# A change to a kernel

A Trainium2 kernel in raw Bass. Each change is traced through the code before it is run; then its result is given, and at the end why.

## The inputs

From the reference program:

~~~python
D_MODEL = 1024
BATCH = 1
SEQ = 256
DEPTH = 2
CHUNK = 64
EPS = 1e-6
SGU_BLOCK = 128
SGU_GROUPS = 8
SGU_WIDTH = D_MODEL // 2
SGU_GDIM = SGU_WIDTH // SGU_GROUPS
GDN_HEADS = 4
GDN_DK = 128
GDN_DV = 128
GDN_CONV = 4
GDN_QK = GDN_HEADS * GDN_DK
GDN_V = GDN_HEADS * GDN_DV
CONV_CH = 2 * GDN_QK + GDN_V
IN_EVEN = 2 * SGU_WIDTH + CONV_CH + GDN_V + 2 * GDN_HEADS
SPLITS_EVEN = (SGU_WIDTH, 2 * SGU_WIDTH, 2 * SGU_WIDTH + CONV_CH,
               2 * SGU_WIDTH + CONV_CH + GDN_V, 2 * SGU_WIDTH + CONV_CH + GDN_V + GDN_HEADS)
MIX_EVEN = SGU_WIDTH + GDN_V
SB_HEADS = 16
SB_DIM = D_MODEL // SB_HEADS
SB_BLOCK = 128
D_FF = 2816
N_EXPERTS = 8
TOP_K = 2
N_EVEN = (DEPTH + 1) // 2
N_ODD = DEPTH // 2
kernel_name = 'hybrid_sgu_gdn_stickbreak_moe_trunk'
~~~

The reference program's inputs, by name, type and shape:

~~~text
x: float32 [1, 256, 1024]
e_norm1: float32 [1, 1024]
e_w_in: float32 [1, 1024, 3080]
e_sgu_ln_g: float32 [1, 512]
e_sgu_ln_b: float32 [1, 512]
e_sgu_w: float32 [1, 8, 128, 128]
e_sgu_b: float32 [1, 8, 128]
e_conv_w: float32 [1, 4, 1536]
e_a_log: float32 [1, 4]
e_dt_bias: float32 [1, 4]
e_o_norm: float32 [1, 128]
e_w_out: float32 [1, 1024, 1024]
e_norm2: float32 [1, 1024]
e_ffn_w1: float32 [1, 1024, 2816]
e_ffn_w3: float32 [1, 1024, 2816]
e_ffn_w2: float32 [1, 2816, 1024]
o_norm1: float32 [1, 1024]
o_w_qkv: float32 [1, 1024, 3072]
o_w_out: float32 [1, 1024, 1024]
o_norm2: float32 [1, 1024]
o_router: float32 [1, 1024, 8]
o_moe_w1: float32 [1, 8, 1024, 2816]
o_moe_w3: float32 [1, 8, 1024, 2816]
o_moe_w2: float32 [1, 8, 2816, 1024]
final_norm: float32 [1024]
~~~

## The kernel

This version passes the check below. Parts that the changes do not touch are left out, as marked.

~~~python
import math
from collections import namedtuple
from contextlib import ExitStack
import concourse.bass as bass
from concourse import mybir
F32 = mybir.dt.float32
F32R = mybir.dt.float32r
I32 = mybir.dt.int32
ALU = mybir.AluOpType
ACT = mybir.ActivationFunctionType
# ... lines 11 to 17 stand in the diff
          o_w_out, o_norm2, o_router, o_moe_w1, o_moe_w3, o_moe_w2, final_norm, out):
    SEQ, D = x.shape[1], x.shape[2]
    TILES, DC = SEQ // P, D // P
# ... lines 21 to 23 left out
    H = e_a_log.shape[1]
# ... lines 25 to 27 left out
    CH = 64
    NCH = SEQ // CH
    U = H * TILES
    SB_H, SB_D = 16, 64
    FF = e_ffn_w1.shape[2]
    FC = FF // P
    NE = o_router.shape[2]
    CW = 256
    SLOTS, SMALL = P, 64
# ... lines 37 to 42 left out
    R_EVEN, RING, SPLITS = 5, 11, 3
    N_IN, N_OUT, N_QKV = 12, D // CW, 3 * D // CW
    N_QK = 2 * D // CW
    FG = FF // CW
# ... lines 47 to 49 left out
    A_WO = A_QKV + N_QKV
    A_MOE = A_WO + N_OUT
    assert PER % RING == 0 and PER % SPLITS == 0 and FG == 11
    HC = DC // 2
# ... lines 54 to 57 left out
    ITEM = {at_up(g, half): ("up", g, half) for g in range(FG) for half in range(2)}
# ... lines 59 to 72 left out
    HALF, HB = FF // 2, FC // 2
    UP_COLS = ((0, 512), (512, 512), (1024, HALF - 1024))
    def big(q):
        return q % 2 == 0
    PHASE = [(q, a) for q in range(NE) for a in range(2 if big(q) else 1)]
    PHASES = len(PHASE)
    LAST = [max(n for n in range(PHASES) if PHASE[n][0] == q) for q in range(NE)]
    WORK = [("up", 0), ("up", 1)]
# ... lines 81 to 101 stand in the diff
                n_raw += 1
# ... lines 103 to 133 stand in the diff
    ARRIVE_ON = [RING + k for k in range(ARRIVE - RING)] + sorted(range(RING), key=lambda s: dense_last[s])
    def arrive_sem(v):
        return ARRIVE_ON[v % ARRIVE]
    def arrive_base(k):
        return 0 if k >= RING else 32 * sum(slot_of(m) == k for m in range(A_MOE))
# ... lines 139 to 154 stand in the diff
            return e_w_in[0], w_in_cols[i]
        if i < A_FFN:
# ... lines 157 to 160 left out
    with ExitStack() as ctx:
        def sb(name, shape, dt=F32, stack=ctx):
            return stack.enter_context(nc.sbuf_tensor(name, shape, dt))
        def sem(name):
            return ctx.enter_context(nc.semaphore(name))
        PIECE = DC * CW
# ... lines 167 to 170 left out
        x_hi = sb("x_hi", [P, DC, SEQ], F32R)
        x_lo = sb("x_lo", [P, DC, SEQ], F32R)
# ... lines 173 to 183 stand in the diff
        level = sb("level", [P, LEVELS, P])
        iota = sb("iota", [P, P])
# ... lines 186 to 188 left out
        ba = sb("ba", [P, TILES, 2 * H])
# ... lines 190 to 197 stand in the diff
        mv = sb("mv", [P, TILES, 2])
# ... lines 199 to 229 left out
        def in_ring(lo, n):
            if lo < ARENAS[0][1]:
                return arena_a[:, lo:lo + n]
            return arena_c[:, lo - ARENAS[1][0]:lo - ARENAS[1][0] + n]
# ... lines 234 to 252 left out
        def over(start):
            at = [start]
            def put(name, shape, dt=F32):
                t = nc.alloc_sbuf_tensor_at(name, shape, dt, offset=at[0])
                at[0] += -(-4 * math.prod(shape[1:]) // 32) * 32
                return t
            return put, at
        put, end = over(level_at)
        sel_p = put("sel_p", [P, TILES, SLOTS])
        sel_w = put("sel_w", [P, TILES, SLOTS])
        back = put("back", [SLOTS, TILES, P])
        assert end[0] <= level_at + 4 * LEVELS * P
        y_exp = over(gain_at + 4 * D)[0]("y_exp", [SLOTS, D])
        put, end = over(x_at)
        xg_hi = put("xg_hi", [P, DC, SLOTS], F32R)
        xg_lo = put("xg_lo", [P, DC, SLOTS], F32R)
        u_act = put("u_act", [P, HALF])
        xg_raw = put("xg_raw", [P, DC, SMALL])
        assert end[0] <= gain_at
        put, end = over(odd_at)
        m_hi = [put(f"m_hi{k}", [P, HB, P], F32R) for k in range(2)]
        m_lo = [put(f"m_lo{k}", [P, HB, P], F32R) for k in range(2)]
        assert end[0] <= nc.sbuf_usable_end
        m_raw = [over(odd_at + 4 * HALF * k)[0](f"m_raw{k}", [P, HB, P]) for k in range(2)]
# ... lines 277 to 288 stand in the diff
        R7 = NE - 1
        rank4 = y_exp[:, 0:4 * R7 * R7].rearrange("p (k a b) -> p k a b", k=4, a=R7)
# ... lines 291 to 298 left out
        ps = ctx.enter_context(nc.psum_tensor("ps", [P, 8, 512], F32))
# ... lines 300 to 305 left out
        ring_in = [sem(f"ring_in{i}") for i in range(ARRIVE)]
        hi_done, lo_done, piece_used = sem("hi_done"), sem("lo_done"), sem("piece_used")
# ... lines 308 to 335 left out
        silu_done, act_ready, hT_done, hTh_ready, hTl_ready = (
            sem(n) for n in ("silu_done", "act_ready", "hT_done", "hTh_ready", "hTl_ready"))
# ... lines 338 to 344 left out
        prep_col, prep_done, gather_done, back_done, xgh_ready, xgl_ready, back_ready = (
            sem(n) for n in ("prep_col", "prep_done", "gather_done", "back_done", "xgh_ready", "xgl_ready", "back_ready"))
        y_act, y_vec, scat_done, scat_added = sem("y_act"), sem("y_vec"), sem("scat_done"), sem("scat_added")
        raw_used, gated_done, order_ready = sem("raw_used"), sem("gated_done"), sem("order_ready")
        out_ready, out_sem = sem("out_ready"), sem("out_sem")
        block = ctx.enter_context(nc.Block())
        PARTS = len(UP_COLS)
        ACT0, TURN0 = TILES * FG, FG
# ... lines 353 to 362 left out
        def turn_blocks(b):
# ... lines 364 to 370 stand in the diff
                p = STEPS[v - 1]
                if LAST[p.q] == p.n:
                    return p.q
            return None
        def used(eng, i, n=None):
            eng.wait_ge(piece_used, i + 1 if n is None else n * PER + (i + 1))
        def count(n, per, c):
            return c if n is None else n * per + c
        def product(pe, o, a_hi, a_lo, b_hi, b_lo, first, last):
            pe.matmul(o, a_hi, b_hi, start=first, stop=False)
            pe.matmul(o, a_hi, b_lo, start=False, stop=False)
            return pe.matmul(o, a_lo, b_hi, start=False, stop=last)
        @block.sync
        def _(sp):
# ... lines 385 to 408 left out
            for i in range(A_MOE):
# ... lines 410 to 414 left out
                if A_FFN <= i < A_QKV:
                    for m, w, rows, cs in item_sources(i - A_FFN, e_ffn_w1, e_ffn_w3, e_ffn_w2):
                        src = w[0, rows, cs]
                        if ITEM[i - A_FFN][0] == "up":
                            src = src.rearrange("(c p) n -> p c n", p=P)
# ... lines 420 to 426 stand in the diff
                    waited[0] = units
# ... lines 428 to 451 stand in the diff
                    for m, w, rows, cs in item_sources(p, o_moe_w1, o_moe_w3, o_moe_w2):
                        src = w[0][bass.ds(e, 1), rows, cs]
                        if ITEM[p][0] == "up":
                            src = src.rearrange("e (c p) n -> p (e c) n", p=P)
# ... lines 456 to 554 left out
        def _(act):
# ... lines 556 to 576 left out
            def split_hi(i, n=None):
                if n is None:
# ... lines 579 to 581 left out
                    slot = slots[i]
                else:
                    slot, turn = (i - A_ITEM) % RING, (i - A_ITEM) // RING
# ... lines 585 to 595 stand in the diff
            split_hi(1)
            act.wait_ge(ld_ba, 16)
            act.activation(ba_hi[:, :, :], w_ba[:, :, :], ACT.Copy).then_inc(bah_ready, 1)
# ... lines 599 to 776 left out
            head_hi(SB_H // 2 - 1)
# ... lines 778 to 787 stand in the diff
            def gathered(q):
                for b in range(2):
# ... lines 790 to 800 stand in the diff
                    act.wait_ge(hT_done, TURN0 + PARTS * n)
                for b, (c0, w) in enumerate(UP_COLS):
                    act.activation(u_act[:, c0:c0 + w], ps[:, b, 0:w], ACT.Silu).then_inc(silu_done, 1)
            def turned_hi(n, parts=range(PARTS)):
                for b in parts:
# ... lines 806 to 842 stand in the diff
                act.activation(y_exp[:, 512:D], ps[0:SLOTS, 1, :], ACT.Copy).then_inc(y_act, 1)
            def evac_xg(k):
                for b in range(2):
                    act.wait_ge(gather_done, k * 2 + (2 * NE + b + 1))
                    act.activation(x_hi[:, 4 * b:4 * b + 4, 0:SLOTS], ps[:, 6 + b, :].rearrange("p (c n) -> p c n", c=4),
                                   ACT.Copy).then_inc(xgh_ready, 1)
# ... lines 849 to 854 stand in the diff
                    evac_xg(it)
                    ffn(1, A_ITEM, ACT1, TURN1, 0, it, ALL_PARTS, {PER - 1: lambda: evac_y(it)})
# ... lines 857 to 859 left out
        def _(pe):
# ... lines 861 to 1221 left out
            def turn_up(n, parts=range(PARTS)):
                pe.wait_ge(act_ready, ACT0 + PARTS * (n + 1))
                for b in parts:
                    if n == 0 and b == 2:
                        pe.wait_ge(hTl_ready, TURN0 + 1)
# ... lines 1227 to 1314 stand in the diff
                    pe.wait_ge(hTl_ready, TURN0 + PARTS * (n + 1))
                    if st.q and (n == 0 or PHASE[n - 1][0] != st.q):
                        pe.wait_ge(y_act, st.q)
# ... lines 1318 to 1343 stand in the diff
                pe.wait_ge(prep_done, k * 2 + 2 * (NE + 1))
                pe.wait_ge(xgl_ready, k * 2 + 2 * NE)
# ... lines 1346 to 1379 left out
        def _(vec):
# ... lines 1381 to 1390 left out
            def norm(k, last=False, between=None):
# ... lines 1392 to 1398 left out
                if not last:
                    for b in range(4):
                        vec.wait_ge(xh_ready, 4 * k + b + 1)
                        cs = slice(2 * b, 2 * b + 2)
                        tt(x_lo[:, cs, :], ps[:, b, :].rearrange("p (c n) -> p c n", c=2), x_hi[:, cs, :].bitcast(F32),
                           ALU.subtract).then_inc(xl_ready, 1)
            def split_lo(i, n=None):
                vec.wait_ge(hi_done, count(n, PER, i + 1))
# ... lines 1407 to 1416 stand in the diff
                for k in range(KCONV - 1):
# ... lines 1418 to 1651 left out
            head_out(SB_H // 2 - 1)
# ... lines 1653 to 1660 stand in the diff
            vec.tensor_copy(logits_T, ps[0:NE, 6, 0:SEQ]).then_inc(lgT_ready, 1)
# ... lines 1662 to 1690 left out
            def places(q, source=nat):
                n = SLOTS if big(q) else SMALL
                for t in range(TILES):
                    ts(sel_p[:, t, 0:n], iota[:, 0:n], source[:, t, q:q + 1], source[:, 2 + t, q:q + 1], ALU.is_equal,
                       ALU.mult).then_inc(prep_done, 1)
            def places_gated(q, source=nat):
                n = SLOTS if big(q) else SMALL
                slot = iota[:, 0:n].unsqueeze(1).to_broadcast([P, SLOTS // n, n])
                for t in range(TILES):
                    ts(sel_w[:, t, :].rearrange("p (a n) -> p a n", n=n), slot, source[:, t, q:q + 1], source[:, 4 + t, q:q + 1],
                       ALU.is_equal, ALU.mult).then_inc(gated_done, 1)
# ... lines 1702 to 1709 left out
            for t in range(TILES):
# ... lines 1711 to 1719 stand in the diff
                e_of = iota[:, 0:R7].unsqueeze(2).to_broadcast([P, R7, R7])
                tt(rank4[:, 0], theirs, own_c, ALU.is_gt)
                tt(rank4[:, 1], theirs, own_c, ALU.is_equal)
# ... lines 1723 to 1733 stand in the diff
                after(vec.tensor_copy(tab[:, :, 0:1], nat[:, :, 0:1]))
                vec.tensor_copy(order_i[0:1, :], tab[0:1, 6, 0:NE]).then_inc(order_ready, 1)
            def list_items():
# ... lines 1737 to 1753 left out
            def gathered(q):
                for b in range(2):
                    vec.wait_ge(xgh_ready, 2 * q + b + 1)
                    src = ps[:, gather_bank(q, b), :]
                    if big(q):
# ... lines 1759 to 1766 stand in the diff
                    tt(u_act[:, c0:c0 + w], u_act[:, c0:c0 + w], ps[:, 3 + b, 0:w], ALU.mult).then_inc(act_ready, 1)
            def turned_lo(n, parts=range(PARTS)):
                for b in parts:
                    vec.wait_ge(hTh_ready, TURN0 + PARTS * n + b + 1)
                    blocks = turn_blocks(b)
# ... lines 1772 to 1837 stand in the diff
                vec.tensor_copy(col6[:, :, :, :], table[:, :, :, bass.ds(k, 1)]).then_inc(prep_col, 1)
                vec.wait_ge(prep_col, it + 1)
# ... lines 1840 to 1881 left out
def kernel(**inputs):
# ... lines 1883 to 1888 left out
    for name in _INS:
        a = _np.ascontiguousarray(inputs[name])
        arrays[f"in_{name}_dram"] = a
        args.append(nc.dram_tensor(f"in_{name}_dram", a.shape, _mybir.dt.from_np(a.dtype), kind="ExternalInput").ap())
    for i, (shape, dtype) in enumerate(_OUTS):
        dt = _mybir.dt.from_np(_np.dtype(dtype))
        args.append(nc.dram_tensor(f"out_{i}_dram", shape, dt, kind="ExternalOutput").ap())
# ... lines 1896 to 1899 left out
~~~

## The check

Each version is built for the chip and then run in the instruction-level simulator with its race detector on. The run must end, and the outputs must be finite and agree with the reference within bounds. A version can fail by a data race, a semaphore race, a deadlock, NaN or inf, wrong values, a read of memory that it has not written, or a refusal by the build. The simulator fills memory that was never written with NaN and refuses most reads of bytes that still belong to an earlier tile. The race detector takes semaphore waits and drains, with what follows from them, as order. Queue order serves between TensorE's matmuls and transposes, except in the row-tile case below; on another engine it does not order a compute instruction's write after an earlier compute instruction's read, whatever the distance. It also counts as data races, when nothing orders them, two engines on one PSUM bank and 32-partition quadrant, reads included; two matmuls from different row tiles of one tiling mode into one bank and quadrant; and two Pool instructions in which different Q7 cores both read or both write the same 16 partitions, the cores being counted from each operand's start partition. A wait on an engine's compute instruction covers its earlier compute instructions. Most reads of SBUF or PSUM bytes last written under another tensor's name are refused, padding included.

## Change 1, to the kernel above

~~~diff
--- before.py
+++ after.py
@@ -11,7 +11,8 @@
 AX = mybir.AxisListType
 P = 128
 EPS = 1e-6
-Step = namedtuple("Step", "kind n q a j hook part size big at ends")
+Step = namedtuple("Step", "kind n q a j part size big at ends pieces")
+Piece = namedtuple("Piece", "kind q a part size big last")
 EXP_LN = "natural_log_exp_and_others"
 def trunk(nc, x, e_norm1, e_w_in, e_sgu_ln_g, e_sgu_ln_b, e_sgu_w, e_sgu_b, e_conv_w, e_a_log,
           e_dt_bias, e_o_norm, e_w_out, e_norm2, e_ffn_w1, e_ffn_w3, e_ffn_w2, o_norm1, o_w_qkv,
@@ -81,21 +82,30 @@
     for n in range(2, PHASES):
         WORK += [("down", n - 2), ("up", n)]
     WORK += [("down", PHASES - 2), ("down", PHASES - 1)]
-    STEPS, n_big, n_raw = [], 0, 0
+    STEPS, PIECES, n_big, n_raw = [], [], 0, 0
+    def new_piece(*what):
+        PIECES.append(Piece(*what, None))
+        return len(PIECES) - 1
     for kind, n in WORK:
         q, a = PHASE[n]
+        todo = []
         if kind == "up":
-            todo = [Step(kind, n, q, a, j, None, (j // 2, j % 2), HALF if big(q) else FF, big(q), 0, False) for j in range(2 * DC)]
+            for j in range(2 * DC):
+                part, halves = (j // 2, j % 2), (a,) if big(q) else (0, 1)
+                on = [(new_piece(kind, q, half, part, HALF, big(q)), 0) for half in halves]
+                todo.append(Step(kind, n, q, a, j, part, HALF, big(q), 0, False, on))
         else:
-            todo = []
-            for half in ((a,) if big(q) else (0, 1)):
-                for j in range(0, HB, 2):
-                    at = len(todo)
-                    hook = at if big(q) else at // 2 if at % 2 == 0 else None
-                    todo.append(Step(kind, n, q, half, at, hook, (j, min(2, HB - j)), min(2, HB - j) * D, big(q), 0, False))
+            for half in (a,) if big(q) else (0, 1):
+                for j in range(HB):
+                    if j % 2 == 0:
+                        v = new_piece(kind, q, half, (j, min(2, HB - j)), min(2, HB - j) * D, big(q))
+                    todo.append(Step(kind, n, q, half, len(todo), j, D, big(q), 0, False, [(v, (j % 2) * D)]))
         todo[-1] = todo[-1]._replace(ends=True)
         for st in todo:
-            STEPS.append(st._replace(at=n_big if big(q) else n_raw))
+            at = n_big if big(q) else n_raw
+            STEPS.append(st._replace(at=at))
+            for v, _ in st.pieces:
+                PIECES[v] = PIECES[v]._replace(last=at)
             if big(q):
                 n_big += 1
             else:
@@ -103,31 +113,33 @@
     A_ITEM = A_MOE + n_big
     ARENAS = ((0, R_EVEN * DC * CW), (R_EVEN * DC * CW, RING * DC * CW))
     ARRIVE = 18
+    def claim(taken, lo, hi, mark):
+        over = [x for x in taken if x[0] < hi and lo < x[1]]
+        left = [x for x in taken if not (x[0] < hi and lo < x[1])]
+        for x in over:
+            if x[0] < lo:
+                left.append((x[0], lo, x[2]))
+            if hi < x[1]:
+                left.append((hi, x[1], x[2]))
+        taken[:] = left + [(lo, hi, mark)]
+        return [x[2] for x in over]
     def place_pieces():
         dense_end = {}
         for i in range(A_MOE):
             dense_end[slot_of(i)] = i
-        taken = [(slot * DC * CW, (slot + 1) * DC * CW, "unit", i) for slot, i in dense_end.items()]
+        taken = [(slot * DC * CW, (slot + 1) * DC * CW, (True, i)) for slot, i in dense_end.items()]
         at = slot_of(A_MOE) * DC * CW
         arena = 0 if at < ARENAS[0][1] else 1
         where = []
-        for st in STEPS:
-            if at + st.size > ARENAS[arena][1]:
+        for pc in PIECES:
+            if at + pc.size > ARENAS[arena][1]:
                 arena = 1 - arena
                 at = ARENAS[arena][0]
-            lo, hi = at, at + st.size
-            over = [x for x in taken if x[0] < hi and lo < x[1]]
-            taken = [x for x in taken if not (x[0] < hi and lo < x[1])]
-            for x in over:
-                if x[0] < lo:
-                    taken.append((x[0], lo, x[2], x[3]))
-                if hi < x[1]:
-                    taken.append((hi, x[1], x[2], x[3]))
-            units = max([x[3] + 1 for x in over if x[2] == "unit"], default=0)
-            raws = max([x[3] + 1 for x in over if x[2] == "raw"], default=0)
-            taken.append((lo, hi, "unit", A_MOE + st.at) if st.big else (lo, hi, "raw", st.at))
-            where.append((lo, units, raws))
-            at = hi
+            old = claim(taken, at, at + pc.size, (pc.big, (A_MOE if pc.big else 0) + pc.last))
+            units = max([i + 1 for unit, i in old if unit], default=0)
+            raws = max([i + 1 for unit, i in old if not unit], default=0)
+            where.append((at, units, raws))
+            at += pc.size
         return where
     WHERE = place_pieces()
     dense_last = {s: max(i for i in range(A_MOE) if slot_of(i) == s) for s in range(RING)}
@@ -139,16 +151,38 @@
     def arrive_count(v):
         return arrive_base(arrive_sem(v)) + 16 * (v // ARRIVE + 1)
     def arrive_end(k):
-        return arrive_base(k) + 16 * sum(arrive_sem(v) == k for v in range(len(STEPS)))
+        return arrive_base(k) + 16 * sum(arrive_sem(v) == k for v in range(len(PIECES)))
     seen_units = seen_raws = 0
-    for v, st in enumerate(STEPS):
+    for v, pc in enumerate(PIECES):
         seen_units, seen_raws = max(seen_units, WHERE[v][1]), max(seen_raws, WHERE[v][2])
         if v < ARRIVE:
             k = arrive_sem(v)
             assert k >= RING or seen_units > dense_last[k]
         else:
-            old = STEPS[v - ARRIVE]
-            assert (seen_units > A_MOE + old.at) if old.big else (seen_raws > old.at)
+            old = PIECES[v - ARRIVE]
+            assert (seen_units > A_MOE + old.last) if old.big else (seen_raws > old.last)
+    SPLIT_ROOM = SPLITS * DC * CW
+    def place_units():
+        taken = [((i % SPLITS) * DC * CW, (i % SPLITS + 1) * DC * CW, i) for i in range(A_MOE - SPLITS, A_MOE)]
+        at, spot, behind = (A_MOE % SPLITS) * DC * CW, {}, {}
+        raws_needed = [raws for _, _, raws in WHERE]
+        raw_step = [s for s, st in enumerate(STEPS) if not st.big]
+        step_of = {A_MOE + st.at: s for s, st in enumerate(STEPS) if st.big}
+        for s, st in enumerate(STEPS):
+            if not st.big:
+                continue
+            if at + st.size > SPLIT_ROOM:
+                at = 0
+            last = max(claim(taken, at, at + st.size, A_MOE + st.at))
+            spot[st.at] = (at, last)
+            raws = max(raws_needed[:st.pieces[0][0] + 1])
+            free = step_of.get(last, last - A_MOE)
+            if raws:
+                free = max(free, raw_step[raws - 1])
+            behind.setdefault(free, []).append(s)
+            at += st.size
+        return spot, behind
+    SPOT, BEHIND = place_units()
     w_in_cols = [QKV0 + CW * i for i in range(6)] + [GATE0, GATE0 + CW] + [SGU_W, SGU_W + CW] + [0, CW]
     def projection(i):
         if i < A_OUT:
@@ -173,11 +207,13 @@
         gain_at = nc.sbuf_base
         gain = sb("gain", [P, 2, D])
         ident = sb("ident", [P, P])
+        ones_at = nc.sbuf_base
         ones = sb("ones", [P, P])
         masks_at = nc.sbuf_base
         neg_ones = sb("neg_ones", [P, P])
         tri_blk = sb("tri_blk", [P, P])
         blk_ones = sb("blk_ones", [P, P])
+        before_at = nc.sbuf_base
         before = sb("before", [P, P])
         neg_after = sb("neg_after", [P, P])
         level_at = nc.sbuf_base
@@ -190,8 +226,11 @@
         w_ba = sb("w_ba", [P, DC, 2 * H])
         ba_hi = sb("ba_hi", [P, DC, 2 * H], F32R)
         ba_lo = sb("ba_lo", [P, DC, 2 * H], F32R)
-        w_hi = [sb(f"w_hi{i}", [P, PIECE], F32R) for i in range(SPLITS)]
-        w_lo = [sb(f"w_lo{i}", [P, PIECE], F32R) for i in range(SPLITS)]
+        all_hi = sb("all_hi", [P, SPLITS * PIECE], F32R)
+        all_lo = sb("all_lo", [P, SPLITS * PIECE], F32R)
+        w_hi, w_lo = ([w[:, i * PIECE:(i + 1) * PIECE] for i in range(SPLITS)] for w in (all_hi, all_lo))
+        def unit(w, st):
+            return w[:, SPOT[st.at][0]:SPOT[st.at][0] + st.size]
         const = sb("const", [P, 4])
         eps_col, one_col, qscale_col = const[:, 0:1], const[:, 1:2], const[:, 2:3]
         bn = sb("bn", [P, TILES, 6])
@@ -277,12 +316,16 @@
         put, end = over(masks_at)
         logits = put("logits", [P, TILES, NE])
         r2 = put("r2", [P, 8, TILES, NE])
+        assert end[0] <= before_at
+        put, end = over(before_at)
         nat = put("nat", [P, 8, NE])
         tab = put("tab", [P, 8, NK])
         col6 = put("col6", [P, 3, TILES, 1])
         item_i = put("item_i", [1, 3, 8], I32)
         order_i = put("order_i", [1, 8], I32)
-        assert end[0] <= masks_at + 3 * 4 * P
+        assert end[0] <= level_at
+        y_small = over(ones_at)[0]("y_small", [P, 512])
+        back_last = over(level_at)[0]("back_last", [SLOTS, TILES, P])
         table = tab[:, 0:6, :].rearrange("p (k t) n -> p k t n", t=TILES)
         logits_T = back[0:NE, :, :].rearrange("p t n -> p (t n)")
         rt = y_exp[:, 0:3 * TILES * NE * NE].rearrange("p (k a b) -> p k a b", k=3, a=TILES * NE)
@@ -364,7 +407,15 @@
             return range(4 * b, min(4 * b + 4, HB))
         def gather_bank(q, b):
             return 6 + b if q == 0 else 3 + b
-        MOE_SCAT = (5, 0, 1, 2)
+        SCAT = {q: (5, 4, 0, 1) if big(q) else (2, 5, 4, 0) for q in range(NE - 1)}
+        SCAT[NE - 1] = (5, 0, 1, 2)
+        TURN_AT, GATHER_AT = {True: 3, False: 5}, 5
+        SCAT_AT = {0: ((10, (0, 1)), (12, (2, 3))), 1: ((17, (0, 1)), (19, (2, 3)))}
+        BACK_AT, LAST_BACK_AT = (7, 14), 20
+        SCATTERED = [0] + [q for k in range(1, NE // 2) for q in (2 * k, 2 * k - 1)] + [NE - 1]
+        NTH = {q: k for k, q in enumerate(SCATTERED)}
+        def scattered_in(q):
+            return [k for k in (q - 1, q - 2) if k >= 0] if q % 2 else []
         def finished_before(st):
             v = STEPS.index(st)
             if st.j == 0 and v and STEPS[v - 1].kind == "down":
@@ -420,7 +471,7 @@
                         sp.dma_start(destination(slots[i], i - A_FFN, m), src).then_inc(ring_in[slots[i]], 16)
                 else:
                     load_projection(i)
-            def load_step(v, st, e):
+            def load_piece(v, pc, e):
                 lo, units, raws = WHERE[v]
                 if units > waited[0]:
                     sp.wait_ge(lo_done, units)
@@ -428,24 +479,23 @@
                 if raws > waited[1]:
                     sp.wait_ge(raw_used, raws)
                     waited[1] = raws
-                if st.kind == "up":
-                    c, w = st.part
-                    cols = slice(st.a * HALF, (st.a + 1) * HALF) if st.big else slice(0, FF)
-                    src = (o_moe_w1, o_moe_w3)[w][0][bass.ds(e, 1), c * P:(c + 1) * P, cols].rearrange("e p n -> p (e n)")
-                    dst = in_ring(lo, st.size)
+                rows = slice(pc.a * HALF, (pc.a + 1) * HALF)
+                if pc.kind == "up":
+                    c, w = pc.part
+                    src = (o_moe_w1, o_moe_w3)[w][0][bass.ds(e, 1), c * P:(c + 1) * P, rows].rearrange("e p n -> p (e n)")
+                    dst = in_ring(lo, pc.size)
                 else:
-                    j, nb = st.part
-                    rows = slice(st.a * HALF, (st.a + 1) * HALF)
+                    j, nb = pc.part
                     src = o_moe_w2[0][bass.ds(e, 1), rows, :].rearrange("e (j p) d -> p (e j) d", p=P)[:, j:j + nb, :]
-                    dst = in_ring(lo, st.size).rearrange("p (j d) -> p j d", j=nb)
+                    dst = in_ring(lo, pc.size).rearrange("p (j d) -> p j d", j=nb)
                 sp.dma_start(dst, src).then_inc(ring_in[arrive_sem(v)], 16)
             waited, expert_of = [0, 0], {0: 0}
-            for v, st in enumerate(STEPS):
-                if st.q not in expert_of:
+            for v, pc in enumerate(PIECES):
+                if pc.q not in expert_of:
                     if len(expert_of) == 1:
                         sp.wait_ge(order_ready, 1)
-                    expert_of[st.q] = sp.value_load(order_i[0:1, st.q:st.q + 1], min_val=0, max_val=NE - 1)
-                load_step(v, st, expert_of[st.q])
+                    expert_of[pc.q] = sp.value_load(order_i[0:1, pc.q:pc.q + 1], min_val=0, max_val=NE - 1)
+                load_piece(v, pc, expert_of[pc.q])
             def load_item(it, e):
                 for p in range(PER):
                     sp.wait_ge(lo_done, sp.snap(it * PER + (A_ITEM + p - RING + 1)))
@@ -585,11 +635,11 @@
                     act.wait_ge(ring_in[slot], n * PER_SLOT + arrive_end(slot) + 32 * (turn + 1))
                     used(act, i - SPLITS, n)
                 act.activation(w_hi[i % SPLITS][:, :], ring[slot][:, :], ACT.Copy).then_inc(hi_done, 1)
-            def split_step_hi(v):
-                st, i = STEPS[v], A_MOE + STEPS[v].at
+            def split_step_hi(st):
+                (v, off), = st.pieces
                 act.wait_ge(ring_in[arrive_sem(v)], arrive_count(v))
-                used(act, i - SPLITS)
-                act.activation(w_hi[i % SPLITS][:, 0:st.size], in_ring(WHERE[v][0], st.size), ACT.Copy).then_inc(hi_done, 1)
+                used(act, SPOT[st.at][1])
+                act.activation(unit(all_hi, st), in_ring(WHERE[v][0] + off, st.size), ACT.Copy).then_inc(hi_done, 1)
             act.wait_ge(vec_own, 1)
             act.preload_act_table_set(EXP_LN)
             norm(0, between=lambda: split_hi(0))
@@ -778,10 +828,12 @@
             act.wait_ge(ld_wr, 16)
             act.activation(wr_hi[:, :, :], w_router[:, :, :], ACT.Copy).then_inc(wrh_ready, 1)
             split_hi(A_MOE - 1)
-            split_step_hi(0)
-            split_step_hi(1)
+            for b in (-3, -2):
+                for s in BEHIND.get(b, ()):
+                    split_step_hi(STEPS[s])
             norm(3)
-            split_step_hi(2)
+            for s in BEHIND[-1]:
+                split_step_hi(STEPS[s])
             act.wait_ge(r_d, 1)
             act.activation(r_small[:, 1], r_small[:, 0], ACT.Exp).then_inc(r_exp, 1)
             act.preload_act_table(ACT.Silu)
@@ -790,11 +842,11 @@
                     act.wait_ge(gather_done, 2 * q + b + 1)
                     src = ps[:, gather_bank(q, b), :]
                     if big(q):
-                        act.activation(xg_hi[:, 4 * b:4 * b + 4, :], src.rearrange("p (c n) -> p c n", c=4), ACT.Copy)\
-                            .then_inc(xgh_ready, 1)
+                        ins = act.activation(xg_hi[:, 4 * b:4 * b + 4, :], src.rearrange("p (c n) -> p c n", c=4), ACT.Copy)
                     else:
-                        act.activation(xg_raw[:, 4 * b:4 * b + 2, :], src[:, 0:2 * SMALL].rearrange("p (c n) -> p c n", c=2),
-                                       ACT.Copy).then_inc(xgh_ready, 1)
+                        ins = act.activation(xg_raw[:, 4 * b:4 * b + 4, :], src[:, 0:4 * SMALL].rearrange("p (c n) -> p c n", c=4),
+                                             ACT.Copy)
+                    ins.then_inc(xgh_ready, 1)
             def silu_up(n):
                 stepped(act, last_step("up", n))
                 if n:
@@ -806,37 +858,36 @@
                     act.wait_ge(hT_done, TURN0 + PARTS * n + b + 1)
                     blocks = turn_blocks(b)
                     src = ps[:, turn_bank(n, b), 0:P * len(blocks)].rearrange("p (j n) -> p j n", n=P)
-                    if big(PHASE[n][0]):
-                        dst = m_hi[n % 2][:, blocks[0]:blocks[-1] + 1, :]
-                    else:
-                        src, dst = src[:, 0:2, :], m_raw[n % 2][:, blocks[0]:blocks[0] + 2, :]
-                    act.activation(dst, src, ACT.Copy).then_inc(hTh_ready, 1)
+                    m = m_hi if big(PHASE[n][0]) else m_raw
+                    act.activation(m[n % 2][:, blocks[0]:blocks[-1] + 1, :], src, ACT.Copy).then_inc(hTh_ready, 1)
             def finished(q):
                 stepped(act, last_step("down", LAST[q]))
                 if big(q):
                     ins = act.activation(y_exp[:, 512:D], ps[:, 7, :], ACT.Copy)
                 else:
-                    ins = act.activation(y_exp[SMALL:P, 0:512], ps[SMALL:P, 6, :], ACT.Copy)
+                    ins = act.activation(y_small[SMALL:P, :], ps[SMALL:P, 6, :], ACT.Copy)
                 ins.then_inc(y_act, 1)
             gathered(0)
-            for v, st in enumerate(STEPS):
+            for s, st in enumerate(STEPS):
                 if finished_before(st) is not None:
                     finished(finished_before(st))
-                if st.kind == "up" and st.n == 1 and st.j == 0:
-                    silu_up(0)
-                    turned_hi(0, (0, 1))
-                if st.kind == "up" and st.n == 1 and st.j == 4:
-                    turned_hi(0, (2,))
+                if st.kind == "up" and st.n == 1:
+                    if st.j == 0:
+                        silu_up(0)
+                    if st.j == 3:
+                        turned_hi(0, (0, 1))
+                    if st.j == 7:
+                        turned_hi(0, (2,))
                 if st.kind == "down" and st.n + 1 < PHASES:
                     q = PHASE[st.n + 1][0]
-                    if st.hook == 0:
+                    if st.j == 0:
                         silu_up(st.n + 1)
-                    if st.hook == 1:
+                    if st.j == TURN_AT[st.big]:
                         turned_hi(st.n + 1)
-                    if st.hook == 2 and LAST[q] == st.n + 1 and q + 1 < NE:
+                    if st.j == GATHER_AT and LAST[q] == st.n + 1 and q + 1 < NE:
                         gathered(q + 1)
-                if v + SPLITS < len(STEPS) and STEPS[v + SPLITS].big:
-                    split_step_hi(v + SPLITS)
+                for k in BEHIND.get(s, ()):
+                    split_step_hi(STEPS[k])
             finished(NE - 1)
             def evac_y(n):
                 used(act, A_ITEM + PER - 1, n)
@@ -849,6 +900,7 @@
             act.wait_ge(items_ready, 1)
             n_more = act.value_load(item_i[0:1, 0, 0:1], min_val=0, max_val=7)
             with act.If(n_more > 0):
+                used(act, A_ITEM - 1)
                 with act.Fori(0, n_more) as it:
                     for p in range(SPLITS):
                         split_hi(A_ITEM + p, it)
@@ -1227,88 +1279,86 @@
                     for i, j in enumerate(turn_blocks(b)):
                         last = pe.transpose(ps[:, turn_bank(n, b), i * P:(i + 1) * P], u_act[:, j * P:(j + 1) * P], ident[:, :])
                     last.then_inc(hT_done, 1)
-            def way_back(q):
-                pe.wait_ge(gated_done, TILES * (q + 1))
-                if q:
-                    pe.wait_ge(scat_added, 4 * (q - 1) + 1)
+            def way_back(q, bank=3):
+                pe.wait_ge(gated_done, TILES * (NTH[q] + 1))
                 for t in range(TILES):
-                    last = pe.transpose(ps[0:SLOTS, 5, t * P:(t + 1) * P], sel_w[:, t, :], ident[:, :])
+                    last = pe.transpose(ps[0:SLOTS, bank, t * P:(t + 1) * P], sel_w[:, t, :], ident[:, :])
                 last.then_inc(back_done, 1)
             def scatter(q, parts=range(4)):
-                pe.wait_ge(hTl_ready, TURN0 + PARTS * min(LAST[q] + 3, PHASES))
-                pe.wait_ge(back_ready, q + 1)
+                k = NTH[q]
+                pe.wait_ge(back_ready, k + 1)
                 pe.wait_ge(y_act, q + 1)
                 pe.wait_ge(y_vec, q + 1)
+                turn = back_last if q == NE - 1 else back
                 for m in parts:
+                    if not big(q) and q < NE - 1 and m:
+                        pe.wait_ge(scat_added, 4 * (k - 1) + m)
                     t, hf = m // 2, m % 2
                     if big(q):
-                        a, y = back[:, t, :], y_exp[:, hf * 512:(hf + 1) * 512]
+                        a, y = turn[:, t, :], y_exp[:, hf * 512:(hf + 1) * 512]
                     else:
                         rows = slice(hf * SMALL, (hf + 1) * SMALL)
-                        a, y = back[rows, t, :], y_exp[rows, 0:512]
-                    mm(ps[:, MOE_SCAT[m], :], a, y, start=True, stop=True).then_inc(scat_done, 1)
-            def up_step(v, st):
+                        a, y = turn[rows, t, :], y_small[rows, :]
+                    mm(ps[:, SCAT[q][m], :], a, y, start=True, stop=True).then_inc(scat_done, 1)
+            def up_step(st):
                 (c, w), o = st.part, 3 * st.part[1]
                 if st.big:
-                    i = A_MOE + st.at
-                    pe.wait_ge(lo_done, i + 1)
-                    hi, lo = w_hi[i % SPLITS], w_lo[i % SPLITS]
+                    pe.wait_ge(lo_done, A_MOE + st.at + 1)
+                    hi, lo = unit(all_hi, st), unit(all_lo, st)
                     for b, (c0, n) in enumerate(UP_COLS):
                         last = product(pe, ps[:, o + b, 0:n], xg_hi[:, c, :], xg_lo[:, c, :], hi[:, c0:c0 + n], lo[:, c0:c0 + n],
                                        c == 0, c == DC - 1)
                     last.then_inc(piece_used, 1)
                     return
-                pe.wait_ge(ring_in[arrive_sem(v)], arrive_count(v))
-                raw = in_ring(WHERE[v][0], st.size)
+                for v, _ in st.pieces:
+                    pe.wait_ge(ring_in[arrive_sem(v)], arrive_count(v))
+                raw = [in_ring(WHERE[v][0], HALF) for v, _ in st.pieces]
                 for b, (c0, n) in enumerate(UP_COLS):
                     for a in range(2):
-                        last = mm(ps[a * SMALL:(a + 1) * SMALL, o + b, 0:n], xg_raw[:, c, :], raw[:, a * HALF + c0:a * HALF + c0 + n],
+                        last = mm(ps[a * SMALL:(a + 1) * SMALL, o + b, 0:n], xg_raw[:, c, :], raw[a][:, c0:c0 + n],
                                   start=(c == 0), stop=(c == DC - 1))
                 last.then_inc(raw_used, 1)
-            def down_step(v, st):
-                j0, nb = st.part
+            def down_step(st):
+                j = st.part
+                first, end = st.a == 0 and j == 0, st.a == 1 and j == HB - 1
                 if st.big:
-                    i = A_MOE + st.at
-                    pe.wait_ge(lo_done, i + 1)
-                    for k in range(nb):
-                        j = j0 + k
-                        for hf in range(2):
-                            cs = slice(k * D + hf * 512, k * D + (hf + 1) * 512)
-                            last = product(pe, ps[:, 6 + hf, :], m_hi[st.n % 2][:, j, :], m_lo[st.n % 2][:, j, :],
-                                           w_hi[i % SPLITS][:, cs], w_lo[i % SPLITS][:, cs],
-                                           st.a == 0 and j == 0, st.a == 1 and j == HB - 1)
+                    pe.wait_ge(lo_done, A_MOE + st.at + 1)
+                    hi, lo = unit(all_hi, st), unit(all_lo, st)
+                    for hf in range(2):
+                        cs = slice(hf * 512, (hf + 1) * 512)
+                        last = product(pe, ps[:, 6 + hf, :], m_hi[st.n % 2][:, j, :], m_lo[st.n % 2][:, j, :], hi[:, cs], lo[:, cs],
+                                       first, end)
                     last.then_inc(piece_used, 1)
                     return
+                (v, off), = st.pieces
                 pe.wait_ge(ring_in[arrive_sem(v)], arrive_count(v))
-                raw = in_ring(WHERE[v][0], st.size)
-                for k in range(nb):
-                    j = j0 + k
-                    for hf in range(2):
-                        last = mm(ps[hf * SMALL:(hf + 1) * SMALL, 6, :], m_raw[st.n % 2][:, j, st.a * SMALL:(st.a + 1) * SMALL],
-                                  raw[:, k * D + hf * 512:k * D + (hf + 1) * 512],
-                                  start=(st.a == 0 and j == 0), stop=(st.a == 1 and j == HB - 1))
+                raw = in_ring(WHERE[v][0] + off, D)
+                for hf in range(2):
+                    last = mm(ps[hf * SMALL:(hf + 1) * SMALL, 6, :], m_raw[st.n % 2][:, j, st.a * SMALL:(st.a + 1) * SMALL],
+                              raw[:, hf * 512:(hf + 1) * 512], start=first, stop=end)
                 last.then_inc(raw_used, 1)
             def before_up(st):
                 q, n = st.q, st.n
+                if n == 0:
+                    if st.j < 2:
+                        pe.wait_ge(xgl_ready, st.j + 1)
+                    return
+                if n == 1:
+                    if st.j == 0:
+                        pe.wait_ge(silu_done, ACT0 + PARTS)
+                    if st.j == 1:
+                        pe.wait_ge(act_ready, ACT0 + PARTS)
+                    if st.j == 3:
+                        turn_up(0, (0, 1))
+                    if st.j == 7:
+                        turn_up(0, (2,))
+                    return
                 if st.j == 0:
-                    if n == 0:
-                        pe.wait_ge(xgl_ready, 1)
-                        return
-                    if n == 1:
-                        turn_up(0, (0, 1))
-                        return
                     pe.wait_ge(xgl_ready, 2 * (q + 1))
                     pe.wait_ge(hTl_ready, TURN0 + PARTS * n)
-                    done = sum(LAST[k] + 1 <= n - 2 for k in range(NE))
+                    done = sum(len(scattered_in(PHASE[k][0])) for k in range(n - 1))
                     if done:
                         pe.wait_ge(scat_added, 4 * done)
-                    turned = sum(LAST[k] <= n - 2 for k in range(NE))
-                    if turned:
-                        pe.wait_ge(back_ready, turned)
-                if n == 0 and st.j == 1:
-                    pe.wait_ge(xgl_ready, 2)
-                if n == 1 and st.j == 4:
-                    turn_up(0, (2,))
             def before_down(st):
                 n, after = st.n, st.n + 1
                 if st.j == 0:
@@ -1318,26 +1368,29 @@
                         pe.wait_ge(y_vec, st.q)
                 if after < PHASES:
                     q = PHASE[after][0]
-                    if st.hook == 1:
+                    if st.j == TURN_AT[st.big]:
                         turn_up(after)
-                    if st.hook == 2 and LAST[q] == after and q + 1 < NE:
+                    if st.j == GATHER_AT and LAST[q] == after and q + 1 < NE:
                         gather(q + 1)
-                if n and LAST[PHASE[n - 1][0]] == n - 1:
-                    if st.hook == 3:
-                        scatter(PHASE[n - 1][0], (0, 1))
-                    if st.hook == 4:
-                        scatter(PHASE[n - 1][0], (2, 3))
-                if st.hook == 5 and LAST[st.q] == n:
-                    way_back(st.q)
+                for k, q in enumerate(scattered_in(st.q)):
+                    if st.j == BACK_AT[k]:
+                        way_back(q)
+                    for at, parts in SCAT_AT[k]:
+                        if st.j == at:
+                            if k == 0 and parts[0] == 2 and after < PHASES:
+                                pe.wait_ge(hTl_ready, TURN0 + PARTS * (after + 1))
+                            scatter(q, parts)
+                if st.q == NE - 1 and st.j == LAST_BACK_AT:
+                    way_back(NE - 1)
             gather(0)
             pe.wait_ge(counts_read, 1)
-            for v, st in enumerate(STEPS):
+            for st in STEPS:
                 if st.kind == "up":
                     before_up(st)
-                    up_step(v, st)
+                    up_step(st)
                 else:
                     before_down(st)
-                    down_step(v, st)
+                    down_step(st)
             pe.wait_ge(scat_added, 4 * (NE - 1))
             scatter(NE - 1)
             def gather_item(k):
@@ -1407,10 +1460,10 @@
                 slot = slots[i] if n is None else (i - A_ITEM) % RING
                 tt(w_lo[i % SPLITS][:, :], ring[slot][:, :], w_hi[i % SPLITS][:, :].bitcast(F32),
                    ALU.subtract).then_inc(lo_done, 1)
-            def split_step_lo(v):
-                st, i = STEPS[v], A_MOE + STEPS[v].at
-                vec.wait_ge(hi_done, i + 1)
-                tt(w_lo[i % SPLITS][:, 0:st.size], in_ring(WHERE[v][0], st.size), w_hi[i % SPLITS][:, 0:st.size].bitcast(F32),
+            def split_step_lo(st):
+                (v, off), = st.pieces
+                vec.wait_ge(hi_done, A_MOE + st.at + 1)
+                tt(unit(all_lo, st), in_ring(WHERE[v][0] + off, st.size), unit(all_hi, st).bitcast(F32),
                    ALU.subtract).then_inc(lo_done, 1)
             def conv(i):
                 vec.wait_ge(act_evac, i + 1)
@@ -1653,8 +1706,9 @@
             vec.wait_ge(wrh_ready, 1)
             tt(wr_lo[:, :, :], w_router[:, :, :], wr_hi[:, :, :].bitcast(F32), ALU.subtract).then_inc(wrl_ready, 1)
             split_lo(A_MOE - 1)
-            split_step_lo(0)
-            split_step_lo(1)
+            for b in (-3, -2):
+                for s in BEHIND.get(b, ()):
+                    split_step_lo(STEPS[s])
             add_banks(2, ATT_OUT_BANKS, A_MOE - 1)
             norm(3)
             vec.wait_ge(lgt_done, 1)
@@ -1711,9 +1765,9 @@
                 after(ts(r2[:, 6, t], r2[:, 1, t], r_small[:, 3, t:t + 1], None, ALU.mult))
                 after(stt(nat[:, 4 + t, :], r2[:, 2, t], r_small[:, 4, t:t + 1], r2[:, 6, t], ALU.mult, ALU.add))
             places_gated(0)
-            def rank_experts():
+            cnt = nat[:, 7, 1:NE]
+            def compare_counts():
                 vec.wait_ge(counts_read, 1)
-                cnt = nat[:, 7, 1:NE]
                 theirs = cnt.unsqueeze(1).to_broadcast([P, R7, R7])
                 own_c = cnt.unsqueeze(2).to_broadcast([P, R7, R7])
                 f_of = iota[:, 0:R7].unsqueeze(1).to_broadcast([P, R7, R7])
@@ -1723,11 +1777,13 @@
                 vec.tensor_copy(rank_at[:, 0:R7 + 1].rearrange("p (a b) -> p a b", b=2)[:, :, 0], iota[:, 3:R7])
                 vec.tensor_copy(rank_at[:, 0:R7 + 1].rearrange("p (a b) -> p a b", b=2)[:, 0:3, 1], iota[:, 0:3])
                 after(tt(rank4[:, 2], f_of, e_of, ALU.is_lt))
+            def rank_experts():
                 after(tt(rank4[:, 1], rank4[:, 1], rank4[:, 2], ALU.mult))
                 after(tt(rank4[:, 0], rank4[:, 0], rank4[:, 1], ALU.add))
                 after(vec.tensor_reduce(rank_of, rank4[:, 0], AX.X, ALU.add))
                 after(tt(rank4[:, 3], rank_of.unsqueeze(1).to_broadcast([P, R7, R7]),
                          rank_at[:, 0:R7].unsqueeze(2).to_broadcast([P, R7, R7]), ALU.is_equal))
+            def order_table():
                 after(tt(moved, nat[:, :, 1:NE].unsqueeze(2).to_broadcast([P, 8, R7, R7]),
                          rank4[:, 3].unsqueeze(1).to_broadcast([P, 8, R7, R7]), ALU.mult))
                 vec.tensor_reduce(tab[:, :, 1:NE], moved, AX.X, ALU.add)
@@ -1759,8 +1815,7 @@
                         tt(xg_lo[:, 4 * b:4 * b + 4, :], src.rearrange("p (c n) -> p c n", c=4),
                            xg_hi[:, 4 * b:4 * b + 4, :].bitcast(F32), ALU.subtract).then_inc(xgl_ready, 1)
                     else:
-                        vec.tensor_copy(xg_raw[:, 4 * b + 2:4 * b + 4, :],
-                                        src[:, 2 * SMALL:4 * SMALL].rearrange("p (c n) -> p c n", c=2)).then_inc(xgl_ready, 1)
+                        vec.sem_inc(xgl_ready, 1)
             def gate_up(n):
                 for b, (c0, w) in enumerate(UP_COLS):
                     vec.wait_ge(silu_done, ACT0 + PARTS * n + b + 1)
@@ -1772,66 +1827,79 @@
                     src = ps[:, turn_bank(n, b), 0:P * len(blocks)].rearrange("p (j n) -> p j n", n=P)
                     if big(PHASE[n][0]):
                         bs = slice(blocks[0], blocks[-1] + 1)
-                        ins = tt(m_lo[n % 2][:, bs, :], src, m_hi[n % 2][:, bs, :].bitcast(F32), ALU.subtract)
+                        tt(m_lo[n % 2][:, bs, :], src, m_hi[n % 2][:, bs, :].bitcast(F32), ALU.subtract).then_inc(hTl_ready, 1)
                     else:
-                        ins = vec.tensor_copy(m_raw[n % 2][:, blocks[2]:blocks[-1] + 1, :], src[:, 2:, :])
-                    ins.then_inc(hTl_ready, 1)
-            def back_out(q):
-                vec.wait_ge(back_done, q + 1)
-                vec.tensor_copy(back[:, :, :].rearrange("p t n -> p (t n)"), ps[0:SLOTS, 5, 0:SEQ]).then_inc(back_ready, 1)
+                        vec.sem_inc(hTl_ready, 1)
+            def back_out(q, bank=3):
+                vec.wait_ge(back_done, NTH[q] + 1)
+                turn = back_last if q == NE - 1 else back
+                vec.tensor_copy(turn[:, :, :].rearrange("p t n -> p (t n)"), ps[0:SLOTS, bank, 0:SEQ]).then_inc(back_ready, 1)
             def finished(q):
                 stepped(vec, last_step("down", LAST[q]))
                 if big(q):
                     ins = vec.tensor_copy(y_exp[:, 0:512], ps[:, 6, :])
                 else:
-                    ins = vec.tensor_copy(y_exp[0:SMALL, 0:512], ps[0:SMALL, 6, :])
+                    ins = vec.tensor_copy(y_small[0:SMALL, :], ps[0:SMALL, 6, :])
                 ins.then_inc(y_vec, 1)
             def add_out(q, parts=range(4)):
                 for m in parts:
                     t, hf = m // 2, m % 2
                     cs = slice(hf * 512, (hf + 1) * 512)
-                    vec.wait_ge(scat_done, 4 * q + m + 1)
-                    tt(h[:, t, cs], h[:, t, cs], ps[:, MOE_SCAT[m], :], ALU.add).then_inc(scat_added, 1)
+                    vec.wait_ge(scat_done, 4 * NTH[q] + m + 1)
+                    tt(h[:, t, cs], h[:, t, cs], ps[:, SCAT[q][m], :], ALU.add).then_inc(scat_added, 1)
             gathered(0)
-            split_step_lo(2)
-            for v, st in enumerate(STEPS):
+            for s in BEHIND[-1]:
+                split_step_lo(STEPS[s])
+            for s, st in enumerate(STEPS):
                 if finished_before(st) is not None:
                     finished(finished_before(st))
                 if st.kind == "up" and st.n == 0:
-                    if st.j == 1:
+                    if st.j == 2:
+                        compare_counts()
+                    if st.j == 5:
                         rank_experts()
+                    if st.j == 8:
+                        order_table()
+                    if st.j == 11:
+                        places(1, tab)
+                if st.kind == "up" and st.n == 2 and st.j == 0:
+                    list_items()
+                if st.kind == "up" and st.n == 1:
+                    if st.j == 0:
+                        gate_up(0)
                     if st.j == 3:
-                        places(1, tab)
-                    if st.j == 5:
-                        list_items()
-                if st.kind == "up" and st.n == 1 and st.j == 0:
-                    gate_up(0)
-                    turned_lo(0, (0, 1))
-                if st.kind == "up" and st.n == 1 and st.j == 4:
-                    turned_lo(0, (2,))
+                        turned_lo(0, (0, 1))
+                    if st.j == 7:
+                        turned_lo(0, (2,))
                 if st.kind == "down":
-                    n, following = st.n, st.n + 1
+                    following = st.n + 1
                     if following < PHASES:
                         q = PHASE[following][0]
-                        if st.hook == 0:
+                        if st.j == 0:
                             gate_up(following)
-                        if st.hook == 1:
+                        if st.j == TURN_AT[st.big]:
                             turned_lo(following)
-                        if st.hook == 2 and LAST[q] == following and q + 1 < NE:
+                        if st.j == GATHER_AT and LAST[q] == following and q + 1 < NE:
                             gathered(q + 1)
                             if q + 2 < NE:
                                 places(q + 2, tab)
-                    if n and LAST[PHASE[n - 1][0]] == n - 1:
-                        if st.hook == 3:
-                            add_out(PHASE[n - 1][0], (0, 1))
-                        if st.hook == 4:
-                            add_out(PHASE[n - 1][0], (2, 3))
-                    if st.hook == 5 and LAST[st.q] == n:
-                        back_out(st.q)
-                        if st.q + 1 < NE:
-                            places_gated(st.q + 1, tab)
-                if v + SPLITS < len(STEPS) and STEPS[v + SPLITS].big:
-                    split_step_lo(v + SPLITS)
+                    for k, q in enumerate(scattered_in(st.q)):
+                        if k == 0 and st.j == 1 and q:
+                            places_gated(q, tab)
+                        if st.j == BACK_AT[k]:
+                            back_out(q)
+                        for at, parts in SCAT_AT[k]:
+                            if st.j == at:
+                                add_out(q, parts)
+                        if k == 1 and st.j == SCAT_AT[0][1][0]:
+                            places_gated(q, tab)
+                    if st.q == NE - 1:
+                        if st.j == SCAT_AT[1][1][0]:
+                            places_gated(NE - 1, tab)
+                        if st.j == LAST_BACK_AT:
+                            back_out(NE - 1)
+                for k in BEHIND.get(s, ()):
+                    split_step_lo(STEPS[k])
             finished(NE - 1)
             add_out(NE - 1)
             def prep_item(it, k):
~~~

### Trace

1. The hunks, in order.
 - Step/Piece: DMA pieces are separated from compute steps. A small "up" step now has two 1408-float pieces; "down" steps are one block of D floats, two per piece.
 - `claim`, `place_pieces`, `place_units`: ring placement per piece; split buffers become one room of 6144 floats, with `SPOT` and `BEHIND`.
 - SBUF names: `all_hi`/`all_lo`, `y_small` at `ones_at`, `back_last` at `level_at`, `nat`/`tab`/`col6`/`item_i`/`order_i` moved to `before_at`.
 - `SCAT`, `SCAT_AT`, `BACK_AT`, `SCATTERED`: new banks and times for way-back and scatter.
 - SP: `load_piece`. ACT: splits by `BEHIND`, whole small evacuations, `used(act, A_ITEM - 1)`. PE: finer steps, new waits. Vector: `sem_inc` for small cases, routing work split into three parts, new scatter order.

2. Lists by hand. Phases are 0:(0,0), 1:(0,1), 2:(1,0), 3:(2,0), 4:(2,1), 5:(3,0) ... 11:(7,0). The work is up0, up1, down0, up2, down1, up3, down2 ... up11, down10, down11. Big downs have j 0..10 and small ones 0..21. `SCATTERED` = 0,2,1,4,3,6,5,7. j = 20 exists in down11.

3. SBUF overlays. `ones`, `neg_ones`, `tri_blk` and `blk_ones` are 512 B each, so `y_small` (2048 B) ends exactly at `before_at`. `logits` (64) and `r2` (512) lie under it and are finished before any expert result exists. From `before_at`: nat 256, col6 32, item_i 96, order_i 32, plus tab. The old assert gave 64+512+416+tab ≤ 1536, so tab ≤ 544 and the new sum is ≤ 960, below 1024. Does a matmul still read `before` or `neg_after` once `nat` is written? The routing lines are left out; nothing printed shows such a read.

4. Who writes `y_small`? ACT writes rows 64..127 and Vector rows 0..63, both in `finished`. Small scatters read `y_small[rows, :]` after `y_act` and `y_vec`. Expert 1 is written after down2, read in down5 at j 17 and 19, and expert 3 overwrites it after down5 through `stepped`. `y_exp` of expert 2 is written after down4, when scatter(0) in down2 is over. Both lifetimes hold.

5. Split room. With A_MOE%3 = 0, steps 0..3 sit at 0, 1408, 2816, 4224, claiming units A_MOE-3, -2, -1, -1. Step 4 would end at 7040, wraps to 0 and claims step 0. Starting at 2048 or 4096 also yields a -1 entry, so `BEHIND[-1]` exists. Each claimed maximum is nondecreasing around the lap, as is the prefix maximum of raws, so splits stay in unit order as `hi_done` requires. `used(act, SPOT[st.at][1])` covers PE reads; `hi_done` then covers `all_lo`.

6. Can a split block its own release? It is issued after the helper work of step `free`, where `free` is the later of the last claimed step and `raw_step[raws - 1]`. PE reaches that step with only earlier splits. SP needs `lo_done` of units about fifteen pieces back, split earlier in the same order. The item loop returns to aligned thirds, and `used(act, A_ITEM - 1)` waits for every earlier unit first.

7. Arrival semaphores. Eighteen are in rotation. The arenas hold 7 and 8 pieces of 1408, about 15 live, so reuse after 18 has margin. The first 18 pieces are all 1408, and the pieces before piece 7 already cover five slots. Build-time asserts test the rest; the start slot is not printed, so mixed laps cannot be fully run.

8. Up1 over up0. `before_up` j = 0 waits `silu_done` for banks 0..2; j = 1 waits `act_ready` before banks 3..5. turn_up(0) parts 0 and 1 move to j = 3 and part 2 to j = 7, with ACT and Vector at the same steps; part 2 also waits `hTl_ready` TURN0+1. This closes.

9. Way-back in bank 3. In down5, turn_up(6) at j = 5 waits `act_ready`, so gate_up(6) has left bank 3 before j = 7. Gathers, also in banks 3 and 4, occur only in big downs. way_back(1) at j = 14 follows scatter(2), which waited `back_ready`. In down11, bank 3 was freed by the `act_ready` wait of down10.

10. Scatter banks. scatter(2) uses 5 and 4 at j = 10, then 0 and 1 at j = 12 after `hTl_ready` TURN0+21. `turn_bank` is unprinted, but that wait covers every turn read. scatter(1), NTH 2, starts in bank 2; m = 1, 2, 3 wait `scat_added` 5, 6, 7, the reads of banks 5, 4, 0. Small m = 0 and m = 1 use row tiles 0 and 64, in different banks. The Trainium skill's PSUM page makes row-tile writes into one bank and quadrant a collision; within one small scatter none share one. Up7 waits 4*(1+2) = 12, all additions of down2 and down5.

11. `back` and `sel_w`. places_gated(1) at j = 12 follows back_out(2) at 7, hence its `back_done`. back_out(1) at 14 follows add_out(2, (2,3)), so scatter(2) has read `back`. `gated_done` goes 2, 4, 6 ... 16, matching TILES*(NTH+1). Expert 7 writes `back_last` at j = 20, over `sel_p` whose last gather was in down9; prep_item writes `sel_p` only after add_out(7).

12. Does `vec.sem_inc(hTl_ready, 1)` race with a pending `tt(...).then_inc`? The Trainium skill's PSUM page warns that a sequencer increment is no completion signal for earlier engine work. Here the preceding wait needs `hTh_ready` of phase n, which needs PE past `hTl_ready` of phase n-1; the old increments have landed. For `xgl_ready`, gather(q) likewise follows up steps that waited it. The data itself is ACT's, covered by the wait. No early satisfaction is possible.

13. Small copies. ACT takes 4*64 = 256 columns per gather bank, filling all eight chunks of `xg_raw`. `m_raw` gets blocks 0..3, 4..7, 8..10: all 11. No unwritten bytes remain.

14. Routing. compare_counts at j = 2 ends in `after`, rank_experts at 5, order_table at 8, places(1, tab) at 11, before gather(1) in down0. SP needs `order_ready` only at up2's pieces, so up0 can finish. list_items at up2 precedes finished(0), which first overwrites `y_exp`.

15. Weighing. No certain fault appears. The riskiest printed access is the small scatter reusing banks 5, 4, 0, closed by `pe.wait_ge(scat_added, 4 * (k - 1) + m)`. Residual risk lies in the unprinted use of `before` and in the placement asserts. The forecast is a pass.

Verdict before the run: it passes the check (chance of passing: 76 in 100).

### Result

The version passed the check. It also gave the right result on a Trainium2 chip.

## Why change 1 passed

A near version deadlocked:

~~~text
DeadlockException: Deadlock detected!
simulate(): machine quiescent with 54 timeline(s) still parked — deadlock:
  core 0 I-11946: parked on SemWait { wait: SyncWait { sync_type: semaphore, id: 129, ant_name: Some("hi_done"), wait_mode: sem_ge_imm, wait_value: Some(137), wait_reg: None }, receive_overhead_ns: 7 }
  core 0 I-12817: parked on SemWait { wait: SyncWait { sync_type: semaphore, id: 96, ant_name: Some("barrier_Pool_Activation_PE_DVE_SP_gather"), wait_mode: sem_ge_imm, wait_value: Some(4), wait_reg: None }, receive_overhead_ns: 8 }
[cut]
~~~

From that version to this one:

~~~diff
--- before.py
+++ after.py
@@ -166,4 +166,6 @@
         taken = [((i % SPLITS) * DC * CW, (i % SPLITS + 1) * DC * CW, i) for i in range(A_MOE - SPLITS, A_MOE)]
         at, spot, behind = (A_MOE % SPLITS) * DC * CW, {}, {}
+        raws_needed = [raws for _, _, raws in WHERE]
+        raw_step = [s for s, st in enumerate(STEPS) if not st.big]
         step_of = {A_MOE + st.at: s for s, st in enumerate(STEPS) if st.big}
         for s, st in enumerate(STEPS):
@@ -174,5 +176,9 @@
             last = max(claim(taken, at, at + st.size, A_MOE + st.at))
             spot[st.at] = (at, last)
-            behind.setdefault(step_of.get(last, last - A_MOE), []).append(s)
+            raws = max(raws_needed[:st.pieces[0][0] + 1])
+            free = step_of.get(last, last - A_MOE)
+            if raws:
+                free = max(free, raw_step[raws - 1])
+            behind.setdefault(free, []).append(s)
             at += st.size
         return spot, behind
~~~

The easiest break was the place in ACT's in-order stream where a split is issued. `split_step_hi` waits for its piece's arrival. SP loads pieces in order and stops at `sp.wait_ge(raw_used, raws)` when this or an earlier piece lands on bytes of a small expert. PE raises `raw_used` only when that small step has run, and such a step can need ACT's `silu_up`, `turned_hi` or `finished`.

If the split stands ahead of that helper work, ACT waits for SP, SP for PE and PE for ACT. The near version placed splits by the claimed split room alone, `step_of.get(last, last - A_MOE)`. Its message shows a wait for `hi_done` 137. Likely this is `vec.wait_ge(hi_done, A_MOE + st.at + 1)`, with ACT held before the split that would raise it; the printed part does not show most of the other parked instructions.

This version adds `free = max(free, raw_step[raws - 1])`, so the split comes after the helpers of the last small step that must release ring bytes. `max(raws_needed[:st.pieces[0][0] + 1])` takes earlier pieces in as well, because SP's queue is in order. The Vector splits use the same `BEHIND`. The rule is a cyclic wait, from the code; the message shows only the hang.

The trace in hindsight. Step 6 decided it: it asked whether a split could block its own release and named `raw_step[raws - 1]`. It argued only the `lo_done` side, though, and never followed SP's `raw_used` wait through PE back to ACT, which is the cycle the near run points to. Step 15 ranked the small scatter's banks as the riskiest place instead. Step 3 left a doubt over unprinted readers of `before` and `neg_after`, and step 7 one over the unprinted start slot; the simulator pass settles both for the checker, and the right chip result shows no harm there. Steps 8 and 10 also leaned on the unprinted `turn_bank`.

To carry over. When operand splits are moved within an in-order engine stream, place each one behind every release its load needs, including those that earlier loads in the same DMA queue wait for, and not only behind its own buffer's release.
